# SiLU gate of the SSD branch (z projection): activation function, PSUM drain and scaling across ScalarE and VectorE

A Trainium2 kernel in raw Bass, reviewed for correctness before it was run.

## The reference

~~~python
import math
import jax, jax.numpy as jnp
from jax import lax
import numpy as np
D_MODEL = 2048
BATCH = 1
SEQ = 256
DEPTH = 1
DEC_BATCH = 8
DEC_SEQ = 1
PAST_LEN = 2048
PAGE_SIZE = 128
D_MIX = D_MODEL
W_LRU = D_MIX // 2
W_SSD = D_MIX - W_LRU
LRU_HEADS = 16
LRU_BLOCK = W_LRU // LRU_HEADS
LRU_C = 8.0
SSD_HEAD_DIM = 64
SSD_HEADS = W_SSD // SSD_HEAD_DIM
SSD_GROUPS = 2
SSD_HPG = SSD_HEADS // SSD_GROUPS
SSD_STATE = 128
SSD_CHUNK = 128
CONV_W = 4
SSD_CONV_DIM = W_SSD + 2 * SSD_GROUPS * SSD_STATE
IN_COLS = 2 * W_LRU + W_SSD + SSD_CONV_DIM + SSD_HEADS
D_FF = 5632
N_MOD = 9
EPS = 1e-6
kernel_name = "hymba_style_rglru_ssd_macaron_decoder_step"
def rmsnorm(x, g):
    xf = x.astype(jnp.float32)
    y = xf * lax.rsqrt(jnp.mean(xf * xf, axis=-1, keepdims=True) + EPS)
    return (y * g.astype(jnp.float32)).astype(x.dtype)
def modulate(h, shift, scale):
    return h * (1.0 + scale[:, None, :]) + shift[:, None, :]
def swiglu(h, w_up, w_down):
    g, u = jnp.split(h @ w_up, 2, axis=-1)
    return (jax.nn.silu(g) * u) @ w_down
def causal_conv(x, buf, w, b):
    T = x.shape[1]
    xp = jnp.concatenate([buf.astype(x.dtype), x], axis=1)
    y = b
    for k in range(CONV_W):
        y = y + w[k] * xp[:, k:k + T]
    return y, xp[:, xp.shape[1] - (CONV_W - 1):]
def rg_lru(x, h0, w_a, b_a, w_i, b_i, lam):
    Bsz, T, _ = x.shape
    xf = x.astype(jnp.float32)
    xb = xf.reshape(Bsz, T, LRU_HEADS, LRU_BLOCK)
    r = jax.nn.sigmoid(jnp.einsum('bthi,hij->bthj', xb, w_a).reshape(Bsz, T, W_LRU) + b_a)
    i = jax.nn.sigmoid(jnp.einsum('bthi,hij->bthj', xb, w_i).reshape(Bsz, T, W_LRU) + b_i)
    log_a = -LRU_C * r * jax.nn.softplus(-lam.astype(jnp.float32))
    a = jnp.exp(log_a)
    bt = jnp.sqrt(-jnp.expm1(2.0 * log_a)) * (i * xf)
    def combine(e1, e2):
        a1, b1 = e1
        a2, b2 = e2
        return a1 * a2, a2 * b1 + b2
    a_cum, b_cum = lax.associative_scan(combine, (a, bt), axis=1)
    h = a_cum * h0.astype(jnp.float32)[:, None, :] + b_cum
    return h, h[:, -1]
def ssd_scan(x, dt, A, Bm, Cm, h0):
    b, T = x.shape[0], x.shape[1]
    Lc = min(SSD_CHUNK, T)
    pad = (-T) % Lc
    if pad:
        padw = lambda t: jnp.pad(t, [(0, 0), (0, pad)] + [(0, 0)] * (t.ndim - 2))
        x, dt, Bm, Cm = padw(x), padw(dt), padw(Bm), padw(Cm)
    nc = (T + pad) // Lc
    G, E, P, N = SSD_GROUPS, SSD_HPG, SSD_HEAD_DIM, SSD_STATE
    x = x.reshape(b, nc, Lc, G, E, P)
    dt = dt.reshape(b, nc, Lc, G, E)
    Bm = Bm.reshape(b, nc, Lc, G, N)
    Cm = Cm.reshape(b, nc, Lc, G, N)
    dA_cs = jnp.cumsum(dt * A.reshape(G, E), axis=2)
    xdt = x * dt[..., None]
    diff = dA_cs[:, :, :, None] - dA_cs[:, :, None, :]
    causal = jnp.tril(jnp.ones((Lc, Lc), dtype=bool))[:, :, None, None]
    Lmat = jnp.exp(jnp.where(causal, diff, -jnp.inf))
    CB = jnp.einsum('bclgn,bcsgn->bclsg', Cm, Bm)
    M = CB[..., None] * Lmat
    y_diag = jnp.einsum('bclsge,bcsgep->bclgep', M, xdt)
    decay_last = jnp.exp(dA_cs[:, :, -1:] - dA_cs)
    states = jnp.einsum('bclgn,bclge,bclgep->bcgepn', Bm, decay_last, xdt)
    chunk_decay = jnp.exp(dA_cs[:, :, -1])
    def step(h, inp):
        s, d = inp
        return d[..., None, None] * h + s, h
    h_init = h0.astype(jnp.float32).reshape(b, G, E, P, N)
    hT, h_in = lax.scan(step, h_init, (jnp.moveaxis(states, 1, 0), jnp.moveaxis(chunk_decay, 1, 0)))
    h_in = jnp.moveaxis(h_in, 0, 1)
    y_off = jnp.einsum('bclgn,bcgepn,bclge->bclgep', Cm, h_in, jnp.exp(dA_cs))
    y = (y_diag + y_off).reshape(b, nc * Lc, SSD_HEADS, P)[:, :T]
    return y, hT.reshape(b, SSD_HEADS, P, N)
def hybrid_mixer(h, lru_h0, lru_buf0, ssm_h0, ssd_buf0, p):
    Bsz, T, _ = h.shape
    proj = h @ p['w_in']
    o1 = W_LRU
    o2 = o1 + W_LRU
    o3 = o2 + W_SSD
    o4 = o3 + SSD_CONV_DIM
    xl, gl, z, xbc, dt_raw = jnp.split(proj, [o1, o2, o3, o4], axis=-1)
    xl, lru_buf = causal_conv(xl, lru_buf0, p['lru_conv_w'], p['lru_conv_b'])
    hl, lru_hT = rg_lru(xl, lru_h0, p['lru_wa'], p['lru_ba'], p['lru_wi'], p['lru_bi'], p['lru_lambda'])
    out_l = hl * jax.nn.gelu(gl.astype(jnp.float32))
    xbc, ssd_buf = causal_conv(xbc, ssd_buf0, p['ssd_conv_w'], p['ssd_conv_b'])
    xbc = jax.nn.silu(xbc.astype(jnp.float32))
    xs, Bm, Cm = jnp.split(xbc, [W_SSD, W_SSD + SSD_GROUPS * SSD_STATE], axis=-1)
    dt = jax.nn.softplus(dt_raw.astype(jnp.float32) + p['ssd_dt_bias'].astype(jnp.float32))
    A = -jnp.exp(p['ssd_A_log'].astype(jnp.float32))
    xs4 = xs.reshape(Bsz, T, SSD_HEADS, SSD_HEAD_DIM)
    y, ssm_hT = ssd_scan(xs4, dt, A,
                         Bm.reshape(Bsz, T, SSD_GROUPS, SSD_STATE),
                         Cm.reshape(Bsz, T, SSD_GROUPS, SSD_STATE), ssm_h0)
    y = y + p['ssd_D'].astype(jnp.float32)[:, None] * xs4
    y = y.reshape(Bsz, T, W_SSD) * jax.nn.silu(z.astype(jnp.float32))
    y = rmsnorm(y, p['ssd_norm_g'])
    out = jnp.concatenate([out_l, y], axis=-1).astype(h.dtype) @ p['w_out']
    return out, (lru_hT, lru_buf, ssm_hT, ssd_buf)
def decoder_layer(x, c, lru_h0, lru_buf0, ssm_h0, ssd_buf0, p):
    mod = jax.nn.silu(c) @ p['w_ada'] + p['b_ada']
    sh1, sc1, g1, sh2, sc2, g2, sh3, sc3, g3 = jnp.split(mod, N_MOD, axis=-1)
    h = modulate(rmsnorm(x, p['g_ffn1']), sh1, sc1)
    x = x + 0.5 * g1[:, None, :] * swiglu(h, p['w_up1'], p['w_down1'])
    h = modulate(rmsnorm(x, p['g_mix']), sh2, sc2)
    o, new_state = hybrid_mixer(h, lru_h0, lru_buf0, ssm_h0, ssd_buf0, p)
    x = x + g2[:, None, :] * o
    h = modulate(rmsnorm(x, p['g_ffn2']), sh3, sc3)
    x = x + 0.5 * g3[:, None, :] * swiglu(h, p['w_up2'], p['w_down2'])
    return x, new_state
def setup_inputs(seed: int = 0) -> dict:
    key = jax.random.key(seed)
    ks = iter(jax.random.split(key, 48))
    f32 = jnp.float32
    nrm = lambda shape, s: jax.random.normal(next(ks), shape, f32) * s
    L = DEPTH
    u = jax.random.uniform(next(ks), (L, W_LRU), f32, 0.9, 0.999)
    a_base = u ** (1.0 / LRU_C)
    lru_lambda = jnp.log(a_base) - jnp.log1p(-a_base)
    dt0 = jnp.exp(jax.random.uniform(next(ks), (L, SSD_HEADS), f32, math.log(1e-3), math.log(1e-1)))
    ssd_dt_bias = dt0 + jnp.log(-jnp.expm1(-dt0))
    ssd_A_log = jnp.log(jax.random.uniform(next(ks), (L, SSD_HEADS), f32, 1.0, 16.0))
    return {
        'x_prompt': nrm((BATCH, SEQ, D_MODEL), 1.0),
        'x_sample': nrm((DEC_BATCH, DEC_SEQ, D_MODEL), 1.0),
        'c_prompt': nrm((BATCH, D_MODEL), 1.0),
        'c_sample': nrm((DEC_BATCH, D_MODEL), 1.0),
        'state_lru_h': nrm((L, DEC_BATCH, W_LRU), 0.5),
        'state_lru_conv': nrm((L, DEC_BATCH, CONV_W - 1, W_LRU), 1.0),
        'state_ssm': nrm((L, DEC_BATCH, SSD_HEADS, SSD_HEAD_DIM, SSD_STATE), 0.1),
        'state_ssd_conv': nrm((L, DEC_BATCH, CONV_W - 1, SSD_CONV_DIM), 1.0),
        'w_ada': nrm((L, D_MODEL, N_MOD * D_MODEL), 0.5 * D_MODEL ** -0.5),
        'b_ada': nrm((L, N_MOD * D_MODEL), 0.01),
        'g_ffn1': 1.0 + nrm((L, D_MODEL), 0.02),
        'w_up1': nrm((L, D_MODEL, 2 * D_FF), D_MODEL ** -0.5),
        'w_down1': nrm((L, D_FF, D_MODEL), D_FF ** -0.5),
        'g_mix': 1.0 + nrm((L, D_MODEL), 0.02),
        'w_in': nrm((L, D_MODEL, IN_COLS), D_MODEL ** -0.5),
        'lru_conv_w': nrm((L, CONV_W, W_LRU), CONV_W ** -0.5),
        'lru_conv_b': nrm((L, W_LRU), 0.01),
        'lru_wa': nrm((L, LRU_HEADS, LRU_BLOCK, LRU_BLOCK), LRU_BLOCK ** -0.5),
        'lru_ba': nrm((L, W_LRU), 0.01),
        'lru_wi': nrm((L, LRU_HEADS, LRU_BLOCK, LRU_BLOCK), LRU_BLOCK ** -0.5),
        'lru_bi': nrm((L, W_LRU), 0.01),
        'lru_lambda': lru_lambda,
        'ssd_conv_w': nrm((L, CONV_W, SSD_CONV_DIM), CONV_W ** -0.5),
        'ssd_conv_b': nrm((L, SSD_CONV_DIM), 0.01),
        'ssd_dt_bias': ssd_dt_bias,
        'ssd_A_log': ssd_A_log,
        'ssd_D': 1.0 + nrm((L, SSD_HEADS), 0.1),
        'ssd_norm_g': 1.0 + nrm((L, W_SSD), 0.02),
        'w_out': nrm((L, D_MIX, D_MODEL), D_MIX ** -0.5),
        'g_ffn2': 1.0 + nrm((L, D_MODEL), 0.02),
        'w_up2': nrm((L, D_MODEL, 2 * D_FF), D_MODEL ** -0.5),
        'w_down2': nrm((L, D_FF, D_MODEL), D_FF ** -0.5),
        'w_ada_f': nrm((D_MODEL, 2 * D_MODEL), 0.5 * D_MODEL ** -0.5),
        'b_ada_f': nrm((2 * D_MODEL,), 0.01),
        'g_final': 1.0 + nrm((D_MODEL,), 0.02),
    }
def reference(x_prompt, x_sample, c_prompt, c_sample, state_lru_h, state_lru_conv, state_ssm,
              state_ssd_conv, w_ada, b_ada, g_ffn1, w_up1, w_down1, g_mix, w_in, lru_conv_w,
              lru_conv_b, lru_wa, lru_ba, lru_wi, lru_bi, lru_lambda, ssd_conv_w, ssd_conv_b,
              ssd_dt_bias, ssd_A_log, ssd_D, ssd_norm_g, w_out, g_ffn2, w_up2, w_down2,
              w_ada_f, b_ada_f, g_final):
    xp, xs = x_prompt, x_sample
    bp = x_prompt.shape[0]
    dtp = x_prompt.dtype
    new_p = ([], [], [], [])
    new_s = ([], [], [], [])
    for l in range(DEPTH):
        p = {
            'w_ada': w_ada[l], 'b_ada': b_ada[l], 'g_ffn1': g_ffn1[l], 'w_up1': w_up1[l],
            'w_down1': w_down1[l], 'g_mix': g_mix[l], 'w_in': w_in[l],
            'lru_conv_w': lru_conv_w[l], 'lru_conv_b': lru_conv_b[l], 'lru_wa': lru_wa[l],
            'lru_ba': lru_ba[l], 'lru_wi': lru_wi[l], 'lru_bi': lru_bi[l],
            'lru_lambda': lru_lambda[l], 'ssd_conv_w': ssd_conv_w[l], 'ssd_conv_b': ssd_conv_b[l],
            'ssd_dt_bias': ssd_dt_bias[l], 'ssd_A_log': ssd_A_log[l], 'ssd_D': ssd_D[l],
            'ssd_norm_g': ssd_norm_g[l], 'w_out': w_out[l], 'g_ffn2': g_ffn2[l],
            'w_up2': w_up2[l], 'w_down2': w_down2[l],
        }
        xp, sp = decoder_layer(
            xp, c_prompt,
            jnp.zeros((bp, W_LRU), dtp),
            jnp.zeros((bp, CONV_W - 1, W_LRU), dtp),
            jnp.zeros((bp, SSD_HEADS, SSD_HEAD_DIM, SSD_STATE), dtp),
            jnp.zeros((bp, CONV_W - 1, SSD_CONV_DIM), dtp), p)
        xs, ss = decoder_layer(xs, c_sample, state_lru_h[l], state_lru_conv[l], state_ssm[l],
                               state_ssd_conv[l], p)
        for j in range(4):
            new_p[j].append(sp[j])
            new_s[j].append(ss[j])
    def final(x, c):
        shf, scf = jnp.split(jax.nn.silu(c) @ w_ada_f + b_ada_f, 2, axis=-1)
        return modulate(rmsnorm(x, g_final), shf, scf)
    y_prompt = final(xp, c_prompt).astype(x_prompt.dtype)
    y_sample = final(xs, c_sample).astype(x_sample.dtype)
    lru_h_prompt = jnp.stack(new_p[0]).astype(state_lru_h.dtype)
    lru_conv_prompt = jnp.stack(new_p[1]).astype(state_lru_conv.dtype)
    ssm_prompt = jnp.stack(new_p[2]).astype(state_ssm.dtype)
    ssd_conv_prompt = jnp.stack(new_p[3]).astype(state_ssd_conv.dtype)
    lru_h_sample = jnp.stack(new_s[0]).astype(state_lru_h.dtype)
    lru_conv_sample = jnp.stack(new_s[1]).astype(state_lru_conv.dtype)
    ssm_sample = jnp.stack(new_s[2]).astype(state_ssm.dtype)
    ssd_conv_sample = jnp.stack(new_s[3]).astype(state_ssd_conv.dtype)
    return (y_prompt, y_sample, lru_h_prompt, lru_conv_prompt, ssm_prompt, ssd_conv_prompt,
            lru_h_sample, lru_conv_sample, ssm_sample, ssd_conv_sample)
_drawn_inputs = setup_inputs
def setup_inputs(seed=0):
    import zlib
    import numpy as np
    out = dict(_drawn_inputs(seed))
    spreads = {}
    factors = {'g_ffn1': 8.0,
     'lru_ba': 34.135,
     'lru_bi': 8.0,
     'ssd_conv_b': 3.297,
     'ssd_D': 30.303,
     'ssd_norm_g': 64.0,
     'g_ffn2': 22.539,
     'b_ada_f': 4.318,
     'g_final': 8.594}
    for name, (base, spread) in spreads.items():
        noise = np.random.default_rng([zlib.crc32(name.encode()), seed]).standard_normal(out[name].shape)
        drawn = base * np.exp(spread * noise) if base else spread * noise
        out[name] = __import__('jax').numpy.asarray(drawn.astype(out[name].dtype))
    for name, factor in factors.items():
        out[name] = (out[name] * factor).astype(out[name].dtype)
    return out
~~~

## The kernel before

This version passed the check below.

Parts that the change does not touch are left out, as marked.

~~~python
from contextlib import ExitStack, contextmanager
import concourse.bass as bass
from concourse import mybir
F32 = mybir.dt.float32
F32R = mybir.dt.float32r
ALU = mybir.AluOpType
ACT = mybir.ActivationFunctionType
AX_X = mybir.AxisListType.X
P = 128
D = 2048
KD = D // P
NT = 256
NB = 8
COLS = NT + NB
FF = 5632
KF = FF // P
NCHUNK = 2
KC = KF // NCHUNK
UPS = KC // 2
DNS = KD // 2
W = 1024
KW = W // P
NHEAD = 16
NSTATE = 128
CW = 4
CONV_C = W + 2 * 2 * NSTATE
KX = CONV_C // P
IN_COLS = 2 * W + W + CONV_C + NHEAD
EPS = 1e-6
PAIR = 256
PIECE = 4 * PAIR
CPAD = CW - 1 + NT + NB * CW
COUT = CPAD - (CW - 1)
# ... lines 34 to 36 left out
S_XBC = S_FF1 + NCHUNK * (UPS + DNS)
S_DT = S_XBC + 1
S_LRU = S_XBC + KX // 4 + 1
S_Z = S_LRU + KW // 2
S_OUT = S_Z + KW // 4
S_FF2 = S_OUT + KD // 4
S_END = S_FF2 + NCHUNK * (UPS + DNS)
Z_SLOTS = (2, 4, 5, 7)
NORM_STEPS = (S_FF1, S_XBC, S_FF2)
PIECES = {
# ... lines 47 to 50 left out
WIDE = {"full": PAIR, "down": PAIR, "dt": P}
# ... lines 52 to 73 left out
ROW_AT, ROW_COPIES, ROW_TILES, ROWS = packed(blocks_of_rows())
C_TILES = -(-(9 * KD) // P)
OUT_BLOCKS = [
# ... lines 77 to 80 left out
N_ROWB = -(-(ROW_TILES - C_TILES) // 4)
OTHER_ROWS = 16 * (len([c for c in ROW_COPIES if c[2] >= C_TILES]) + 3)
OUT_AT, OUT_COPIES, OUT_TILES, OUT_ROWS = packed(OUT_BLOCKS)
# ... lines 84 to 102 left out
def build(nc, ins, outs):
    with ExitStack() as ctx:
        def sb(name, shape, dt=F32):
            return ctx.enter_context(nc.sbuf_tensor(name, shape, dt))
        def sem(name):
            return ctx.enter_context(nc.semaphore(name))
# ... lines 109 to 127 left out
        samp = sb("samp", [P, KD, NB])
        silu_g = sb("silu_g", [P, 2, COLS])
        ntile = sb("ntile", [P, 4, NT])
        heads_row = sb("heads_row", [1, 3 * NHEAD])
# ... lines 132 to 155 left out
        (xbc, out_l, cin, cfull, cval, xdt, xdec, btok, cbm, s0, s0t, state, spread_b, spread_c,
         gates_w, th, rec, dA, spt, sp2, sp3, sp4, lam2, half_b, exp_a, cst, decl, tot, cdf, dfeat,
         dts_f, dcs_f, xsdt, zs) = layout([
            ("xbc", [P, KX, COLS], F32),
            ("out_l", [P, KW, COLS], F32),
# ... lines 161 to 172 left out
            ("dts_f", [P, KW, NB], F32), ("dcs_f", [P, KW, NB], F32), ("xsdt", [P, KW, NB], F32),
            ("zs", [P, KW, NB], F32)])
        diag, prod_even = (ntile[:, 2 * a:2 * a + 2, :].rearrange("p a n -> p (a n)")
                      .rearrange("p (b n) -> p b n", n=NSTATE) for a in (0, 1))
        prod = [prod_even, part2.rearrange("p a n -> p (a n)")[:, 0:512].rearrange("p (b n) -> p b n", n=NSTATE)]
        gel, aa = silu_g, part
        dtq = part2[:, 0, :]
        dexp = sumsq[0:NB, :, 0:P].rearrange("p a (b h) -> p a b h", h=NHEAD)
# ... lines 181 to 183 left out
        main = ctx.enter_context(nc.psum_tensor("main", [P, 4, 512], F32))
        b4, b5, b6, b7 = (ctx.enter_context(nc.psum_tensor(f"b{n}", [P, 512], F32))
                          for n in range(4, 8))
        w_landed = [sem(f"w_landed{j}") for j in range(4)]
        ada_landed = [sem(f"ada_landed{j}") for j in range(2)]
        first_landed = [sem(f"first_landed{j}") for j in range(4)]
        hi_done, lo_done = sem("hi_done"), sem("lo_done")
        piece_used = sem("piece_used")
        drained = [sem("drained_even"), sem("drained_odd")]
        ada_used, ada_copied = sem("ada_used"), sem("ada_copied")
        ada_turned, mod_ready = sem("ada_turned"), sem("mod_ready")
        act_ready = sem("act_ready")
        consts_ready = sem("consts_ready")
        c_rows, x_rows, other_rows = sem("c_rows"), sem("x_rows"), sem("other_rows")
        rows_turned, rows_placed, c_ready = sem("rows_turned"), sem("rows_placed"), sem("c_ready")
        heads_spread = sem("heads_spread")
        sumsq_ready, sumsq_spread, std_ready = sem("sumsq_ready"), sem("sumsq_spread"), sem("std_ready")
        aff_ready, hhi_ready, h_ready = sem("aff_ready"), sem("hhi_ready"), sem("h_ready")
        act_chain, dve_chain, pool_chain = sem("act_chain"), sem("dve_chain"), sem("pool_chain")
        dt_turned, cs_spread, dt_exp, dA_ready = sem("dt_turned"), sem("cs_spread"), sem("dt_exp"), sem("dA_ready")
        abs_ready, decl_sub, decl_ready, dexp_ready = sem("abs_ready"), sem("decl_sub"), sem("decl_ready"), sem("dexp_ready")
        samp_spread, samp_placed = sem("samp_spread"), sem("samp_placed")
        mix_init, gates_zero, gates_in = sem("mix_init"), sem("gates_zero"), sem("gates_in")
        hist_ready, captured = sem("hist_ready"), sem("captured")
        conv0_ready, conv_ready, xbc_ready = sem("conv0_ready"), sem("conv_ready"), sem("xbc_ready")
        prep_turned, prep_done = sem("prep_turned"), sem("prep_done")
        st_made, st_placed = sem("st_made"), sem("st_placed")
        bc_made, d_ready, e_ready, cexp_raw, m_ready = (sem(n) for n in (
            "bc_made", "d_ready", "e_ready", "cexp_raw", "m_ready"))
        y_made, y_placed = sem("y_made"), sem("y_placed")
        gate_made, gate_taken, decay_tanh, decay_ready, sqrt_ready, hl_ready, out_l_ready, ix_ready = (
            sem(n) for n in ("gate_made", "gate_taken", "decay_tanh", "decay_ready", "sqrt_ready",
                             "hl_ready", "out_l_ready", "ix_ready"))
        diag_ready, diag_spread, spread_done = sem("diag_ready"), sem("diag_spread"), sem("spread_done")
        st_in = [sem(f"st_in{i}") for i in range(4)]
        st_out = [sem(f"st_out{i}") for i in range(4)]
        st_new, st_prod, st_sum = sem("st_new"), sem("st_prod"), sem("st_sum")
        sz_ready = sem("sz_ready")
        out_turned, out_rows_ready, stored = sem("out_turned"), sem("out_rows_ready"), sem("stored")
        y_turned = sem("y_turned")
        y_rows_even, y_rows_odd = sem("y_rows_even"), sem("y_rows_odd")
        h_captured, xdt_ready = sem("h_captured"), sem("xdt_ready")
        w_up = [ins[n][0].rearrange("(k p) n -> p k n", p=P) for n in ("w_up1", "w_up2")]
        w_down = [ins[n][0].rearrange("(k p) n -> p k n", p=P) for n in ("w_down1", "w_down2")]
        w_in = ins["w_in"][0].rearrange("(k p) n -> p k n", p=P)
        w_out = ins["w_out"][0].rearrange("(k p) n -> p k n", p=P)
        w_ada = ins["w_ada"][0].rearrange("(k p) n -> p k n", p=P)
        w_ada_f = ins["w_ada_f"].rearrange("(k p) n -> p k n", p=P)
        ssm_in = ins["state_ssm"][0].rearrange("b (t q) p n -> t (q p) b n", q=2)
        ssm_out = outs["ssm_sample"][0].rearrange("b (t q) p n -> t (q p) b n", q=2)
        def rows_of(name):
            a = ins[name]
            flat = {1: "a -> (a)", 2: "a b -> (a b)", 3: "a b c -> (a b c)",
                    4: "a b c d -> (a b c d)"}[len(a.shape)]
            return (a if len(a.shape) == 1 else a.rearrange(flat)).rearrange("(r p) -> r p", p=P)
        def smallcol(name, n, at=0):
            return small[:, ROW_AT[name] + at:ROW_AT[name] + at + n]
        g_of = {n: smallcol(n, KD) for n in ("g_ffn1", "g_mix", "g_ffn2", "g_final")}
        plan = []
        def ffn_plan(f, s, e, o, vec, up_vecs, down_vecs):
            for c in range(NCHUNK):
                n = up_vecs[c]
                plan.append(("up", s, n, 4, vec, e, o, (f, c, 0)))
                plan.append(("up", s + 4 * n, UPS - 4 * n, 1, None, e + 4 * n, o + 4 * n, (f, c, 4 * n)))
                vec += n
                s, e, o = s + UPS, e + UPS, o + UPS
                done = 4 * down_vecs[c]
                if done:
                    plan.append(("down", s, 1, 4, vec, e, o, (f, c, 0)))
                plan.append(("down", s + done, (DNS - done) // 2, 2, None,
                             e + done // 2, o + done // 2, (f, c, done)))
# ... lines 255 to 269 left out
        E_DT = [g[5] for g in plan if g[0] == "dt"][0]
        XBC_AT = [(g[1], g[5], g[6]) for g in plan if g[0] == "xbc"]
        Z_AT = [(g[1], g[5], g[6]) for g in plan if g[0] == "z"]
        XL_AT = [(g[1], g[5]) for g in plan if g[0] == "lru"]
        DRAIN_GL = [g[6] for g in plan if g[0] == "lru"][0]
        AFF_FINAL = 2 * (KD + 1) + KW + (KD + 1) + 1
        HHI_FINAL = 2 * (KD + 1) + 2 * KW + (KD + 1)
        PIECE_KIND = {"up": "full", "down": "down", "dt": "dt", "xbc": "full", "lru": "full",
# ... lines 278 to 334 left out
        def cin_filled(idx):
            _, par, before = pair_of_conv(idx)
            return drained[par], before + 1
        def conv_params(idx, j):
            if idx < 6:
# ... lines 340 to 473 left out
        def _(act):
            ch = Chain(act, act_chain)
            A = nc.scalar.activation
# ... lines 477 to 493 left out
            def norm_std(n, width):
                act.wait_ge(sumsq_spread, n)
                A(rstd[:, :], b6[:, 0:COLS], ACT.Sqrt, bias=eps[:, 0:1], scale=1.0 / width).then_inc(std_ready, 1)
            def norm_hi(shift, a0, s, inserts):
                act.wait_ge(aff_ready, a0 + 1)
# ... lines 499 to 508 left out
            act.wait_ge(consts_ready, 1)
            A(cT[:, :, 0:9], small[:, 0:9 * KD].rearrange("p (r k) -> p k r", k=KD), ACT.Silu).then_inc(c_ready, 1)
            row_copies(act, False, other_rows)
            for n, name in enumerate(("ssd_dt_bias", "ssd_A_log", "ssd_D")):
# ... lines 513 to 517 left out
            def conv_first(idx):
                step, par, before = pair_of_conv(idx)
                r = idx % 2
                act.wait_ge(piece_used, 8 * step + (8 if par else 4))
                if idx < 2:
                    act.wait_ge(mix_init, 1)
                else:
                    act.wait_ge(captured, idx - 1)
                    act.wait_ge(conv_ready, 2 * (idx - 1))
                A(cin[:, r, :, CW - 1:SAMP0], main[:, 2 * par:2 * par + 2, 0:NT], ACT.Copy)
                A(windows(r)[:, :, :, CW - 1], main[:, 2 * par:2 * par + 2, NT:COLS], ACT.Copy).then_inc(drained[par], 1)
                act.wait_ge(drained[par], before + 1)
                act.wait_ge(hist_ready, idx + 1)
                if idx:
                    act.wait_ge(conv_ready, 2 * idx)
                for j in range(2):
                    w, b = conv_params(idx, j)
                    A(cfull[:, j, :], cin[:, r, j, 0:COUT], ACT.Identity, bias=b,
                      scale=w(0)).then_inc(conv0_ready, 1)
            def xbc_silu(idx):
                act.wait_ge(conv_ready, 2 * (idx + 1))
                A(xbc[:, 2 * idx:2 * idx + 2, :], cval[:, :, :], ACT.Silu).then_inc(xbc_ready, 1)
            def item_exp(k):
                act.wait_ge(d_ready, k + 1)
# ... lines 542 to 544 left out
            def gate_tanh(t):
# ... lines 546 to 548 left out
                for gt, bank in ((0, b4), (1, b7)):
                    A(th[:, gt, t % 2, :], bank[:, 0:COLS], ACT.Tanh, bias=half_b[:, gt, t:t + 1],
                      scale=0.5).then_inc(gate_taken, 1)
            def state_load(n):
                t, bs = item_place(n)
# ... lines 554 to 566 left out
            def act_tasks(kind, t, j):
                u = 4 * t + j
                if kind == "dt" and j == 3:
                    act.wait_ge(piece_used, 8 * S_DT + 8)
                    A(dtq, main[:, 0, 0:COLS], ACT.Copy).then_inc(drained[0], 1)
                    conv_first(1)
                    act.wait_ge(gates_zero, 1)
# ... lines 574 to 578 left out
                if kind == "xbc":
# ... lines 580 to 587 left out
                    if u == 5:
                        act.wait_ge(abs_ready, 1)
                        A(sp3[:, :], sp2[:, :], ACT.Exp, scale=-1.0)
                        A(exp_a[:, :], heads[:, 1, :], ACT.Exp).then_inc(dt_exp, 1)
                    if u == 9:
# ... lines 593 to 615 left out
                    if 15 <= r <= 22:
                        item_exp(r - 7)
                if kind == "lru":
                    if j == 1:
                        conv_first(6 + t)
                    if j >= 2:
                        gate_tanh(2 * t + j - 2)
                    if j == 3:
                        act.wait_ge(gate_taken, 4 * (t + 1))
                        for h in range(2):
                            A(th[:, 0, h, :], th[:, 0, h, :], ACT.Tanh, bias=lam2[:, 2 * t + h:2 * t + h + 1],
                              scale=lam2[:, 2 * t + h:2 * t + h + 1]).then_inc(decay_tanh, 1)
                if (kind == "lru" and j == 0 and t) or (kind == "z" and u == 0):
                    q = t - 1 if kind == "lru" else 3
                    act.wait_ge(piece_used, 8 * (S_LRU + q) + 8)
                    if q:
                        act.wait_ge(out_l_ready, q)
                    A(gel[:, :, :], main[:, 2:4, 0:COLS], ACT.Gelu_apprx_tanh).then_inc(drained[1], 1)
                    act.wait_ge(decay_ready, q + 1)
                    A(th[:, 0, :, :], th[:, 0, :, :], ACT.Sqrt).then_inc(sqrt_ready, 1)
                if kind == "lru" and j < 2:
                    spread_copy(2 * t + j, (spread_b, spread_c)[j][:, :, :])
                if kind == "z" and u == 7:
                    act.wait_ge(piece_used, 8 * S_OUT - 2)
                    for k in range(4):
                        A(h_hi[:, k, :], out_l[:, k, :], ACT.Copy).then_inc(hhi_ready, 1)
                if kind == "z" and u in Z_SLOTS:
                    p_ = Z_SLOTS.index(u)
                    par = p_ % 2
                    act.wait_ge(piece_used, 8 * Z_AT[p_ // 2][0] + (8 if par else 4))
                    act.wait_ge(out_l_ready, 4)
                    if p_:
                        act.wait_ge(sz_ready, p_)
                    A(silu_g[:, :, :], main[:, 2 * par:2 * par + 2, 0:COLS], ACT.Silu).then_inc(drained[par], 1)
                if kind == "z" and u == 7:
                    norm_std(3, W)
                    for k in range(4, KW):
                        A(h_hi[:, k, :], out_l[:, k, :], ACT.Copy).then_inc(hhi_ready, 1)
                    act.wait_ge(piece_used, 8 * S_OUT)
                    for k in range(KW):
                        act.wait_ge(aff_ready, 2 * 17 + k + 1)
                        A(h_hi[:, KW + k, :], xbc[:, k, :], ACT.Copy).then_inc(hhi_ready, 1)
                if kind == "out":
                    if u == 2:
                        act.wait_ge(out_turned, 2)
                        A(outrow[:, 0:4, :], b5[:, :].rearrange("p (a n) -> p a n", n=P), ACT.Copy)
                        A(outrow[:, 4, :], b6[:, 0:P], ACT.Copy).then_inc(out_rows_ready, 1)
                        act.wait_ge(out_rows_ready, 1)
                        for name, r, tile, at, m in OUT_COPIES:
                            dst = outs[name].rearrange({3: "a b c -> (a b c)", 4: "a b c d -> (a b c d)"}[
                                len(outs[name].shape)]).rearrange("(r p) -> r p", p=P)
                            act.dma_start(dst[r:r + m, :], outrow[at:at + m, tile, :]).then_inc(stored, 16)
                        act.wait_ge(prep_done, 3)
                        act.dma_start(outs["ssm_prompt"][0, 0].rearrange("(t q) p n -> (q p) t n", q=2),
                                      s0[:, :, :]).then_inc(stored, 16)
                if kind == "out" and u == 15:
                    hi_piece(S_FF2, 3, "full")
                    norm_std(4, D)
                    norm_hi(SH3, 2 * 17 + KW, S_FF2, {})
            for n, seg in enumerate(plan):
                kind, s_first, count, per, vec0, _, _, what = seg
                nxt = last_kind(n)
                for i, last in turns(act, seg, peel_first=n == 0, peel_last=differs(n)):
                    for k in range(per):
                        s, e_, o_, par = at_step(seg, i, k)
                        follows = nxt if last and k == per - 1 else PIECE_KIND[kind]
                        for j in range(4):
                            pieces_ahead(s, j, PIECE_KIND[kind], follows)
                            if kind == "up" and j == 1:
                                act.wait_ge(piece_used, s * 8 + 4)
                                act.wait_ge(drained[1], o_)
                                A(silu_g[:, :, :], main[:, 0:2, 0:COLS], ACT.Silu).then_inc(drained[0], 1)
                            if kind not in ("up", "down"):
                                act_tasks(kind, what or 0, j)
# ... lines 690 to 696 left out
            for q in range(KW + 2):
# ... lines 698 to 706 left out
                A(yrows[:, :, q * PAIR:(q + 1) * PAIR],
                  main[:, q % 4, :].rearrange("p (c n) -> p c n", c=2), ACT.Copy).then_inc(y_rows_even, 1)
            act.wait_ge(y_turned, KW + 1)
            A(ysrow[:, :], b7[:, 0:P], ACT.Copy).then_inc(y_rows_even, 1)
        @block.vector
        def _(dve):
            ch = Chain(dve, dve_chain)
            TT, TS, STT = dve.tensor_tensor, dve.tensor_scalar, dve.scalar_tensor_tensor
# ... lines 715 to 738 left out
            def make_gain(vec, name):
                dve.wait_ge(mod_ready, vec + 1)
                ch.link(STT(gain[:, :, :], mods[:, vec, :, :], 1.0,
                            g_of[name].unsqueeze(2).to_broadcast([P, KD, 9]), ALU.add, ALU.mult))
            def make_gate(vec, factor):
# ... lines 744 to 749 left out
            def norm(n, shift, a0, h0, s, inserts):
# ... lines 751 to 754 left out
                def lo(k):
                    dve.wait_ge(hhi_ready, a0 + 2 + k)
                    STT(h_lo[:, k, 0:NT], ntile[:, k % 4, :], mods[:, shift, k, 0:1],
                        h_hi[:, k, 0:NT].bitcast(F32), ALU.add, ALU.subtract).then_inc(h_ready, 1)
                for k in range(KD):
                    if k >= 4:
                        dve.wait_ge(h_ready, h0 + k - 3)
                    STT(ntile[:, k % 4, :], x[:, k, 0:NT], gain[:, k, 0:1], rstd[:, 0:NT],
                        ALU.mult, ALU.mult).then_inc(aff_ready, 1)
                    if k == 1:
# ... lines 765 to 770 left out
                lo(KD - 1)
            def add_branch(s, par, before, n0, squares):
                dve.wait_ge(piece_used, s)
                ps = main[:, 2 * par:2 * par + 2, :]
                for h in range(2):
                    xt = x[:, bass.ds(n0 + h, 1), 0:NT]
                    STT(xt, ps[:, h:h + 1, 0:NT], gate[:, bass.ds(n0 + h, 1), 0:1].rearrange("p a b -> p (a b)"),
                        xt, ALU.mult, ALU.add)
                xs = x[:, bass.ds(n0, 2), :]
                TT(part[:, :, NT:COLS], ps[:, :, NT:COLS], gate[:, bass.ds(n0, 2), 1:9],
                   ALU.mult).then_inc(drained[par], 1)
                dve.wait_ge(drained[par], before + 1)
                ch.link(TT(xs[:, :, NT:COLS], xs[:, :, NT:COLS], part[:, :, NT:COLS], ALU.add))
                if squares:
# ... lines 785 to 815 left out
            def conv_taps(idx):
# ... lines 817 to 822 left out
                for w in (1, 2):
                    for j in range(2):
# ... lines 825 to 827 left out
                        tap, _ = conv_params(idx, j)
                        mark = ch.add(STT(cfull[:, j, :], cin[:, r, j, w:w + COUT], tap(w),
                                          cfull[:, j, :], ALU.mult, ALU.add))
                        marks = [mark] if j == 0 and w == 1 else marks + [mark]
                ch.wait()
                for j in range(2):
                    tap, _ = conv_params(idx, j)
                    STT(cval[:, j, 0:NT], cin[:, r, j, 3:3 + NT], tap(3), cfull[:, j, 0:NT], ALU.mult, ALU.add)
                    win = cfull[:, j, SAMP0 - 0:SAMP0 + 4 * NB - 3:4]
                    STT(cval[:, j, NT:COLS], windows(r)[:, j, :, 3], tap(3), win,
                        ALU.mult, ALU.add).then_inc(conv_ready, 1)
            def halves(dst, src_of):
# ... lines 840 to 871 left out
            def item_y(k):
                c, t = k // 8, k % 8
                dve.wait_ge(y_made, k + 1)
                v = xbc[:, t, c * P:(c + 1) * P]
                STT(v, v, dfeat[:, t:t + 1], b6[:, 0:P], ALU.mult, ALU.add).then_inc(y_placed, 1)
            def make_diag(n):
                q, cc = n // 2, n % 2
# ... lines 879 to 889 left out
            def dve_tasks(kind, t, j, s, o_, e_):
# ... lines 891 to 893 left out
                if kind == "xbc":
                    if j in (1, 3) and u != 3:
                        conv_taps(2 * t + j // 2)
                    if u == 4:
# ... lines 898 to 903 left out
                        ch.link(TS(spt[:, 48:56], smallcol("lru_lambda", KW), -1.0, None, ALU.mult))
                        STT(sp2[:, :], spt[:, :], -1.0, spt[:, :], ALU.mult, ALU.max).then_inc(abs_ready, 1)
                    if u == 5:
                        dve.wait_ge(dt_exp, 1)
# ... lines 908 to 912 left out
                        for odd in (15, 13, 11, 9, 7, 5, 3):
                            ch.link(STT(sp4[:, :], sp4[:, :], 1.0 / odd, sp3[:, :], ALU.add, ALU.mult))
                        ch.link(STT(sp4[:, :], sp4[:, :], 1.0, sp2[:, :], ALU.add, ALU.mult))
                        ch.link(TS(spt[:, :], spt[:, :], 0.0, None, ALU.max))
                        ch.link(STT(spt[:, :], sp4[:, :], 2.0, spt[:, :], ALU.mult, ALU.add))
                        TS(lam2[:, :], spt[:, 48:56], 2.0, None, ALU.mult)
                        TS(half_b[:, 0, :], smallcol("lru_ba", KW), 0.5, None, ALU.mult)
                        TS(half_b[:, 1, :], smallcol("lru_bi", KW), 0.5, None, ALU.mult)
                        STT(dA[:, :, :], spt[:, 0:48].rearrange("p (c h) -> p c h", c=3), -1.0,
                            exp_a[:, :].unsqueeze(1).to_broadcast([P, 3, NHEAD]), ALU.mult, ALU.mult).then_inc(dA_ready, 1)
                    if u == 8:
# ... lines 924 to 978 left out
                if (kind == "lru" and t) or kind == "z":
                    q = t - 1 if kind == "lru" else 3
                    if j == 1 and (kind == "lru" or t == 0):
                        dve.wait_ge(sqrt_ready, q + 1)
                        ch.link(TT(th[:, 0, :, :], th[:, 0, :, :], rec[:, :, :], ALU.mult))
                        ch.link(TT(th[:, 0, :, :], th[:, 0, :, :], th[:, 1, :, :], ALU.mult))
                        for h in range(2):
                            ch.add(dve.tensor_tensor_scan(rec[:, h, 0:NT], aa[:, h, 0:NT], th[:, 0, h, 0:NT],
                                                          0.0, ALU.mult, ALU.add))
                        h0v = smallcol("state_lru_h", NB * KW).rearrange("p (b t) -> p t b", t=KW)[:, 2 * q:2 * q + 2, :]
                        ch.link(TT(rec[:, :, NT:COLS], aa[:, :, NT:COLS], h0v, ALU.mult))
                        TT(rec[:, :, NT:COLS], rec[:, :, NT:COLS], th[:, 0, :, NT:COLS], ALU.add).then_inc(hl_ready, 1)
                        dve.wait_ge(hl_ready, q + 1)
                        dve.wait_ge(drained[1], DRAIN_GL + q + 1)
                        TT(out_l[:, 2 * q:2 * q + 2, :], gel[:, :, :], rec[:, :, :], ALU.mult).then_inc(out_l_ready, 1)
                if kind == "lru" and u or kind == "z" and u == 0:
                    sum_item(u - 1 if kind == "lru" else 15)
                if kind == "lru" and j == 3:
                    dve.wait_ge(decay_tanh, 2 * t + 2)
                    if t:
                        dve.wait_ge(h_captured, t)
                        dve.wait_ge(out_l_ready, t)
                    ch.link(TS(rec[:, :, :], th[:, 0, :, :], 1.0, None, ALU.add))
                    ch.link(dve.reciprocal(rec[:, :, :], rec[:, :, :]))
                    TS(aa[:, :, :], rec[:, :, :], 2.0, -1.0, ALU.mult, ALU.add).then_inc(decay_ready, 1)
                    STT(th[:, 1, :, :], th[:, 1, :, :], 1.0, cval[:, :, :], ALU.add, ALU.mult).then_inc(ix_ready, 1)
                def out_l_lo(k):
                    dve.wait_ge(hhi_ready, 2 * 17 + k + 1)
                    TT(h_lo[:, k, :], out_l[:, k, :], h_hi[:, k, :].bitcast(F32), ALU.subtract).then_inc(h_ready, 1)
                if kind == "z" and u == 7:
                    for k in range(4):
                        out_l_lo(k)
                if kind == "z" and u in Z_SLOTS:
                    p_ = Z_SLOTS.index(u)
                    par = p_ % 2
                    if p_ == 0:
                        dve.wait_ge(sumsq_spread, 2)
                        ch.link(dve.memset(sumsq[:, :, :], 0.0))
                    dve.wait_ge(drained[par], Z_AT[p_ // 2][1 + par] + 1)
                    dve.wait_ge(y_placed, 8 + 2 * p_ + 2)
                    v = xbc[:, 2 * p_:2 * p_ + 2, 0:NT]
                    dve.tensor_copy(zs[:, 2 * p_:2 * p_ + 2, :], silu_g[:, :, NT:COLS])
                    TT(v, v, silu_g[:, :, 0:NT], ALU.mult).then_inc(sz_ready, 1)
                    dve.wait_ge(sz_ready, p_ + 1)
                    ch.link(TT(part2[:, :, 0:NT], v, v, ALU.mult))
                    ch.link(TT(sumsq[:, :, 0:NT], sumsq[:, :, 0:NT], part2[:, :, 0:NT], ALU.add))
                if kind == "z" and u == 7:
                    dve.wait_ge(st_sum, 16)
                    ys = xbc[:, 0:KW, NT:COLS]
                    ch.link(TT(ys, ys, dfeat[:, :].unsqueeze(2).to_broadcast([P, KW, NB]), ALU.mult))
                    ch.link(TT(ys, ys, samp[:, 0:KW, :], ALU.add))
                    ch.link(TT(ys, ys, zs[:, :, :], ALU.mult))
                    ch.link(TT(samp[:, 0:KW, :], ys, ys, ALU.mult))
                    dve.tensor_reduce(sumsq[:, 0, NT:COLS], samp[:, 0:KW, :].rearrange("p t b -> p b t"),
                                      AX_X, ALU.add).then_inc(sumsq_ready, 1)
                    dve.wait_ge(std_ready, 3)
                    mark = ch.add(dve.reciprocal(rstd[:, :], rstd[:, :]))
                    for k in range(4, KW):
                        out_l_lo(k)
                    ch.wait(mark)
                    for k in range(KW + 1):
                        if k < KW:
                            STT(xbc[:, k, :], xbc[:, k, :], smallcol("ssd_norm_g", 1, k), rstd[:, :],
                                ALU.mult, ALU.mult).then_inc(aff_ready, 1)
                        if k:
                            dve.wait_ge(hhi_ready, 2 * 17 + KW + k)
                            TT(h_lo[:, KW + k - 1, :], xbc[:, k - 1, :], h_hi[:, KW + k - 1, :].bitcast(F32),
                               ALU.subtract).then_inc(h_ready, 1)
                    make_gate(G2, 1.0)
                    ch.link(dve.memset(sumsq[:, :, :], 0.0))
                if kind == "out" and j in (1, 3):
                    par = j // 2
                    add_branch(8 * (S_OUT + t) + (8 if par else 4), par, (e_, o_)[par], 2 * (2 * t + par), True)
                if kind == "out" and u == 15:
                    dve.memset(part2[:, 0, 0:1], 0.0).then_inc(sumsq_ready, 1)
                    lo_piece(S_FF2, 2, "full")
                    lo_piece(S_FF2, 3, "full")
                    make_gain(SC3, "g_ffn2")
                    norm(4, SH3, 2 * 17 + KD, 3 * KD, S_FF2, {})
            for n, seg in enumerate(plan):
                kind, s_first, count, per, vec0, _, _, what = seg
                nxt = last_kind(n)
                squares = kind == "down" and what[1] == NCHUNK - 1
                if kind == "down" and what[2] == 0 and what[1] == 0:
                    make_gate(G1 if what[0] == 0 else G3, 0.5)
# ... lines 1064 to 1072 left out
                for i, last in turns(dve, seg, peel_first=n == 0, peel_last=differs(n), chain=ch, links=links):
                    for k in range(per):
                        s, e_, o_, par = at_step(seg, i, k)
                        follows = nxt if last and k == per - 1 else PIECE_KIND[kind]
                        for j in range(4):
                            pieces_ahead(s, j, PIECE_KIND[kind], follows)
                            if kind == "up" and j == 3:
# ... lines 1080 to 1082 left out
                                dve.wait_ge(piece_used, s * 8 + 8)
                                dve.wait_ge(drained[0], e_ + 1)
                                dve.wait_ge(act_ready, done)
                                TT(part[:, :, :], silu_g[:, :, :], main[:, 2:4, 0:COLS],
                                   ALU.mult).then_inc(drained[1], 1)
                                dve.wait_ge(drained[1], o_ + 1)
                                hi = act_hi[:, bass.ds(pair * 2, 2), :]
                                ch.link(TS(hi, part[:, :, :], 1.0, None, ALU.mult))
                                TT(act_lo[:, bass.ds(pair * 2, 2), :], part[:, :, :], hi.bitcast(F32),
                                   ALU.subtract).then_inc(act_ready, 1)
                            if kind == "down" and j == 3:
                                n0 = i * (2 * per) + 2 * (what[2] + k)
                                add_branch(s * 8 + 8, par, (e_, o_)[par], n0, squares)
                            if kind not in ("up", "down"):
                                dve_tasks(kind, what or 0, j, s, o_, e_)
# ... lines 1098 to 1112 left out
            def y_odd(q):
                dve.wait_ge(y_turned, q + 1)
                dve.tensor_copy(yrows[:, :, q * PAIR:(q + 1) * PAIR],
                                main[:, q % 4, :].rearrange("p (c n) -> p c n", c=2)).then_inc(y_rows_odd, 1)
            for k in range(KD):
                if k >= 4:
                    dve.wait_ge(y_turned, (k - 4) // 2 + 1)
                STT(ntile[:, k % 4, :], x[:, k, 0:NT], gain[:, k, 0:1], rstd[:, 0:NT],
                    ALU.mult, ALU.mult).then_inc(aff_ready, 1)
                if k % 4 == 2 and k >= 6:
# ... lines 1123 to 1125 left out
        def _(pe):
            MM = nc.tensor.matmul
# ... lines 1128 to 1152 left out
            def sumsq_total(n):
                pe.wait_ge(sumsq_ready, n)
                MM(b6[:, 0:COLS], ones[:, :], sumsq[:, 0, :], start=True, stop=False)
                MM(b6[:, 0:COLS], ones[:, :], sumsq[:, 1, :], start=False, stop=True).then_inc(sumsq_spread, 1)
            def piece(s, m, kind, par, h_base=None, act_base=None, before=None, in_act=False):
                pe.wait_ge(lo_done, s * 8 + (m + 1))
                if before is not None and not (isinstance(before, int) and before == 0):
                    pe.wait_ge(drained[par], before)
                wide = WIDE[kind]
                group = PIECES[kind] if kind != "full" else PIECES[kind][4 * (m // 4):4 * (m // 4) + 4]
                at = sum(group[:m % 4 if kind == "full" else m])
                total = sum(group)
                for kk in range(PIECES[kind][m]):
# ... lines 1166 to 1171 left out
                    for half in range(wide // P):
                        cols = slice(kk * wide + half * P, kk * wide + half * P + P)
                        out = main[:, 2 * par + half, 0:COLS]
                        wh, wl = w_hi[:, m % 4, cols], w_lo[:, m % 4, cols]
                        MM(out, wh, hi[:, k, :], start=k == 0, stop=False)
# ... lines 1177 to 1291 left out
            def pe_tasks(kind, t, j, e_):
                u = 4 * t + j
                if kind == "xbc":
                    if u == 4:
                        pe.wait_ge(drained[0], E_DT + 1)
                        pe.wait_ge(std_ready, 2)
                        turn(b6[:, 0:P], dtq[:, 0:P])
# ... lines 1299 to 1347 left out
            for n, seg in enumerate(plan):
# ... lines 1349 to 1359 left out
                for i, last in turns(pe, seg, peel_first=n == 0):
                    for k in range(per):
                        s, e_, o_, par = at_step(seg, i, k)
                        for j in range(4):
                            if vec0 is not None:
                                ada_product(i + vec0, 4 * k + j)
                            for m in (2 * j, 2 * j + 1):
# ... lines 1367 to 1371 left out
                                else:
                                    par_m, first = par, m == 0
                                piece(s, m, pk, par_m, h_base if m < 4 else None,
                                      act_base, (e_, o_)[par_m] if first else None, kind == "down")
# ... lines 1376 to 1391 left out
_INS = ["x_prompt", "x_sample", "c_prompt", "c_sample", "state_lru_h", "state_lru_conv", "state_ssm",
# ... lines 1393 to 1396 left out
_OUTS = [("y_prompt", (1, NT, D)), ("y_sample", (NB, 1, D)), ("lru_h_prompt", (1, 1, W)),
# ... lines 1398 to 1401 left out
def kernel(**inputs):
# ... lines 1403 to 1408 left out
    for name in _INS:
        a = _np.ascontiguousarray(inputs[name])
        arrays[f"in_{name}"] = a
        ins[name] = nc.dram_tensor(f"in_{name}", a.shape, _mybir.dt.from_np(a.dtype), kind="ExternalInput").ap()
    for name, shape in _OUTS:
        outs[name] = nc.dram_tensor(f"out_{name}", shape, _mybir.dt.float32, kind="ExternalOutput").ap()
# ... lines 1415 to 1418 left out
~~~

## The change

The z gate is rebuilt from the identity silu(z) = 0.5·z·(1 + tanh(z/2)), so ScalarE evaluates Tanh, a function the neighbouring RG-LRU gates already use, instead of Silu. ScalarE writes tanh(z/2) into `silu_g` and signals `z_tanh`. VectorE then forms (tanh + 1)·z straight from PSUM, which is twice the SiLU, and frees the bank pair. The missing factor of one half is folded into the two multiplications that apply the gate, one for the prompt columns and one for the sample columns.

~~~diff
--- before.py
+++ after.py
@@ -217,9 +217,9 @@
         diag_ready, diag_spread, spread_done = sem("diag_ready"), sem("diag_spread"), sem("spread_done")
         st_in = [sem(f"st_in{i}") for i in range(4)]
         st_out = [sem(f"st_out{i}") for i in range(4)]
         st_new, st_prod, st_sum = sem("st_new"), sem("st_prod"), sem("st_sum")
-        sz_ready = sem("sz_ready")
+        z_tanh, sz_ready = sem("z_tanh"), sem("sz_ready")
         out_turned, out_rows_ready, stored = sem("out_turned"), sem("out_rows_ready"), sem("stored")
         y_turned = sem("y_turned")
         y_rows_even, y_rows_odd = sem("y_rows_even"), sem("y_rows_odd")
         h_captured, xdt_ready = sem("h_captured"), sem("xdt_ready")
@@ -645,9 +645,9 @@
                     act.wait_ge(piece_used, 8 * Z_AT[p_ // 2][0] + (8 if par else 4))
                     act.wait_ge(out_l_ready, 4)
                     if p_:
                         act.wait_ge(sz_ready, p_)
-                    A(silu_g[:, :, :], main[:, 2 * par:2 * par + 2, 0:COLS], ACT.Silu).then_inc(drained[par], 1)
+                    A(silu_g[:, :, :], main[:, 2 * par:2 * par + 2, 0:COLS], ACT.Tanh, scale=0.5).then_inc(z_tanh, 1)
                 if kind == "z" and u == 7:
                     norm_std(3, W)
                     for k in range(4, KW):
                         A(h_hi[:, k, :], out_l[:, k, :], ACT.Copy).then_inc(hhi_ready, 1)
@@ -1013,22 +1013,25 @@
                     par = p_ % 2
                     if p_ == 0:
                         dve.wait_ge(sumsq_spread, 2)
                         ch.link(dve.memset(sumsq[:, :, :], 0.0))
+                    dve.wait_ge(z_tanh, p_ + 1)
+                    STT(silu_g[:, :, :], silu_g[:, :, :], 1.0, main[:, 2 * par:2 * par + 2, 0:COLS],
+                        ALU.add, ALU.mult).then_inc(drained[par], 1)
                     dve.wait_ge(drained[par], Z_AT[p_ // 2][1 + par] + 1)
                     dve.wait_ge(y_placed, 8 + 2 * p_ + 2)
                     v = xbc[:, 2 * p_:2 * p_ + 2, 0:NT]
                     dve.tensor_copy(zs[:, 2 * p_:2 * p_ + 2, :], silu_g[:, :, NT:COLS])
-                    TT(v, v, silu_g[:, :, 0:NT], ALU.mult).then_inc(sz_ready, 1)
+                    STT(v, v, 0.5, silu_g[:, :, 0:NT], ALU.mult, ALU.mult).then_inc(sz_ready, 1)
                     dve.wait_ge(sz_ready, p_ + 1)
                     ch.link(TT(part2[:, :, 0:NT], v, v, ALU.mult))
                     ch.link(TT(sumsq[:, :, 0:NT], sumsq[:, :, 0:NT], part2[:, :, 0:NT], ALU.add))
                 if kind == "z" and u == 7:
                     dve.wait_ge(st_sum, 16)
                     ys = xbc[:, 0:KW, NT:COLS]
                     ch.link(TT(ys, ys, dfeat[:, :].unsqueeze(2).to_broadcast([P, KW, NB]), ALU.mult))
                     ch.link(TT(ys, ys, samp[:, 0:KW, :], ALU.add))
-                    ch.link(TT(ys, ys, zs[:, :, :], ALU.mult))
+                    ch.link(STT(ys, ys, 0.5, zs[:, :, :], ALU.mult, ALU.mult))
                     ch.link(TT(samp[:, 0:KW, :], ys, ys, ALU.mult))
                     dve.tensor_reduce(sumsq[:, 0, NT:COLS], samp[:, 0:KW, :].rearrange("p t b -> p b t"),
                                       AX_X, ALU.add).then_inc(sumsq_ready, 1)
                     dve.wait_ge(std_ready, 3)
~~~

## The check

The check is the build for the chip, then a run in the instruction-level simulator with its race detector on. The run must end, and the outputs must be finite and agree with the reference within bounds. The ways it can end:

A. it passes
B. a data race: two accesses to the same memory (SBUF, PSUM or DRAM) that nothing orders, a PSUM bank conflict among them
C. a semaphore race: a wait that different increments can meet, or an increment or clear that is not ordered with a wait and can change what the wait sees
D. deadlock or hang: instructions wait on each other for ever, whether the build finds the cycle, the simulator stops, or the run times out
E. NaN or inf turns up in an output or on the way
F. wrong values: finite, but they differ from the reference by more than the check allows
G. a read of memory that was never written or still holds another tile's data, or an access out of bounds
H. the build refuses the kernel: no space, an operand or instruction that the hardware rules do not allow, or a check of the builder such as low-precision accumulation
I. the chip stops the program with an error

## The review, before the run

**Release of the PSUM pair (most exposed).** `drained[par]` used to be raised by the ScalarE read of `main`. Now VectorE raises it on `STT(silu_g, silu_g, 1.0, main[...], ALU.add, ALU.mult)`. That instruction follows `dve.wait_ge(z_tanh, p_ + 1)`, and `z_tanh` is raised by the Tanh, so both reads of the pair precede the release. PE's writes reach VectorE through `piece_used`, the Tanh and `z_tanh`. PE waits on `drained` before the first piece of a group.

**Counts.** Each of the four z slots still gives one `drained[par]` increment: p_ = 0, 2 for even and p_ = 1, 3 for odd. `Z_AT[p_ // 2][1 + par] + 1` and PE's `(e_, o_)[par_m]` therefore keep their values. `z_tanh` rises 1 to 4 and is awaited at 1 to 4. The slots are selected by Python values, so no runtime loop repeats them.

**Change of incrementing engine.** The last earlier ScalarE increments are `conv_first(9)` on even and the fourth Gelu on odd. Both precede the Tanh in ScalarE order, so `z_tanh` orders them before VectorE's increment. The p_ = 2 increment needs PE pieces 8 to 11, which PE issues only after its wait for p_ = 0. No wait can be met by two unordered increments.

**Deadlock.** Number the z pieces 0 to 15, two per slot u. The explicit tail pieces (`lo_piece(S_FF2, 2, ...)`, `lo_piece(S_FF2, 3, ...)`) suggest that weights are prepared four pieces ahead, so VectorE at slot u needs PE through piece 2u+1.
- Piece 8 waits for the p_ = 0 drain, at VectorE u = 2, which needs PE through piece 5.
- Piece 12 waits for the p_ = 1 drain, at u = 4, which needs piece 9.
- The first out piece waits for p_ = 2, at u = 5, which needs piece 11.
- The second out group waits for p_ = 3, at u = 7, which needs piece 15.

Every requirement lies before the piece it unblocks. At u = 7 VectorE runs `out_l_lo(0..3)` before the gate. ScalarE writes those `h_hi` copies before its last Tanh, after `8 * S_OUT - 2`, so that order closes too. The omitted PE and VectorE tasks are the remaining uncertainty, but they would have to reach at least a slot ahead to form a cycle.

**`silu_g` reuse.** It is also `gel`. ScalarE waits for `out_l_ready` 4 before the first Tanh and for `sz_ready` p_ before each later one. VectorE's new in-place write and both its reads come before that `sz_ready`. The FF2 Silu write comes after the mixer's norm chain.

**Same-engine read after write.** The Trainium skill's VectorE page says the pipeline drain does not make this safe. `dve.wait_ge(drained[par], ...)` stands between the STT and the reads of `silu_g`, and now waits on VectorE's own increment. `zs` is copied before the STT that raises `sz_ready`, which VectorE waits for.

**Operands.** The new STT has one PSUM input, `main`, and one SBUF input. The skill's PSUM page allows VectorE at most one PSUM tensor input. Shapes are [128, 2, 264] on all sides, with exact in-place output. Tanh with a scale and no bias follows the form of the existing `ACT.Exp, scale=-1.0`. One more semaphore leaves 98 named, below the 256 on the core, of which some are reserved.

**Bank conflict.** ScalarE has finished with the pair before VectorE starts, and PE is held off until the release. No two engines meet in a bank.

**Numerics.** `silu_g` holds 2·silu(z). The prompt gets `v * 0.5 * silu_g`. The sample copy `zs` carries the same factor 2 and gets `STT(ys, ys, 0.5, zs, ...)`. Both halves are applied before the squares enter `sumsq`, so the RMS norm and its epsilon see the true values. Cancellation in 1 + tanh for negative z costs about 1e-7 absolute in fp32. All 264 columns are written before they are read.

Least trust: VectorE becoming the releasing engine for `main` at u = 4, because some slot tasks are not visible.

A 0.92, B 0.02, C 0.015, D 0.02, E 0.003, F 0.012, G 0.002, H 0.006, I 0.002
Forecast: A.

## The result

The version passed the check.

## Which parts matter

Each of these was run through the same check:

- the change without its part at lines 649 to 649 (from `A(silu_g[:, :, :], main[:, 2 * par:2 * par + 2, 0:COLS], ACT.Silu).the`) of the kernel before: deadlocked ("DeadlockException: Deadlock detected! / simulate(): machine quiescent with 43 timeline(s) still parked — deadlock: /   core 0 I-1017: parked on SemWait { wait: SyncWait { sync_type: semaphore, id: 111, ant_name: Some("lo_done"), wait_mode: sem_ge_imm, wait_value: Some(378), wait_reg: None }, receive_overhead_ns: 0 }")
- the change without its part at lines 1017 to 1017 (from `dve.wait_ge(drained[par], Z_AT[p_ // 2][1 + par] + 1)`) of the kernel before: deadlocked ("DeadlockException: Deadlock detected! / simulate(): machine quiescent with 42 timeline(s) still parked — deadlock: /   core 0 I-1017: parked on SemWait { wait: SyncWait { sync_type: semaphore, id: 111, ant_name: Some("lo_done"), wait_mode: sem_ge_imm, wait_value: Some(378), wait_reg: None }, receive_overhead_ns: 0 }")

## Why

**The handshake is a pair, and both halves are needed.** ScalarE now writes tanh(z/2) and raises `z_tanh`. VectorE waits with `dve.wait_ge(z_tanh, p_ + 1)`, reads `main`, and raises `drained[par]`. Two runs take one half away, and both deadlock.

- **Without the ScalarE edit,** the old Silu still raises `drained[par]`, and nothing in the program raises `z_tanh`. VectorE reaches its wait for `z_tanh` at 1 in the first z slot, u = 2, and cannot pass it. All of its later work stands behind that wait, including the later weight pieces, the first z gate and the three z gates still to come.
- **Without the VectorE insertion,** ScalarE raises only `z_tanh`, and nobody raises `drained[par]` for the z slots. VectorE reaches `dve.wait_ge(drained[par], Z_AT[p_ // 2][1 + par] + 1)` at the same slot. The next visible even-bank increment in code order is the z slot p_ = 2, removed as well. After it comes `add_branch` in the out phase, which VectorE itself would have to issue later.

Both messages show the same symptom, a wait for `lo_done` at 378. That is 8·47 + 2. From the constants, UPS = 11, DNS = 8 and S_Z = S_FF1 + 46, so if S_FF1 is 0, step 47 is the second z step. A VectorE stopped early in the z phase fits a `lo_done` that stays below that value. The body of `lo_piece` is left out, and the message does not name the waiting engine. The printed wait is therefore the consequence, not the place of the fault.

**The bank pair.** PE may write the pair again only after `drained[par]`. The increment sits on the STT that reads `main`, and that STT follows `z_tanh`, raised by the Tanh that read it first. One increment covers both readers. Raising `drained[par]` from ScalarE right behind the Tanh as well would let PE in while VectorE still reads z, and would raise the count twice per slot (not run).

**The counts.** Each of the four slots still raises `drained[par]` once, so no threshold elsewhere had to move. `z_tanh` goes from 1 to 4 and is awaited at 1 to 4.

**`silu_g`.** From the second z slot on, ScalarE's Tanh overwrites it after `act.wait_ge(sz_ready, p_)`; the first Tanh waits for `out_l_ready` at 4 instead. VectorE's in-place STT, the copy to `zs` and the prompt multiply all come no later than that increment. The existing wait on `drained[par]` now also orders the STT before VectorE's own reads of its result. Raising `drained` on an instruction behind that wait would leave VectorE waiting for its own later increment (not run).

**The numbers.** 0.5·z·(1 + tanh(z/2)) equals silu(z). `silu_g` holds twice that, and the 0.5 appears once on the prompt path and once on the sample path.

The check says little about those two factors. `sumsq` and `rstd` are per column, and the RMS norm that follows divides out any constant factor on a column, except through EPS = 1e-6. Forgetting one 0.5, or both, might well have stayed within the bounds (not run).

**Not settled.** The runs show that the ScalarE edit and the VectorE insertion must go together. They do not isolate the 0.5 factors, the place of the `drained` increment, or the claim that the deadlock margins hold at the later slots other than by the one passing run.

## On a chip

The pass leaves open how accurate (1 + tanh)·z is with the chip's own Tanh table when z is strongly negative and the sum cancels. The Trainium skill's page "ScalarE: Activation LUTs" describes such functions as piecewise cubics, with a budget of 4 ULP for tanh. No run on a chip is shown, and none shows any gain in time.

## The review in hindsight

The forecast of A was right. What decided it was following `drained[par]` to its new owner. The review saw that the STT waits for `z_tanh`, so one increment releases the bank for both readers. It also saw that four slots still give one increment each, so every old threshold stays valid. The two deadlocked runs fit that reading, since either half of the handshake alone leaves VectorE at a wait nobody meets.

The deadlock section leaned on an inferred four-piece lead, because the helper is left out. The review worded the lead as a suggestion and marked the omitted tasks as the remaining uncertainty, which was fair. With that lead, VectorE would have prepared pieces 8 and 9 by u = 2, which is `lo_done` at 378 if S_FF1 is 0 and each piece counts once. The parked wait at 378 suggests that the lead is shorter than the review inferred.

One point in the numerics was too short. It noted that the norm sees true values, but not that a per-column norm would nearly hide a missing 0.5. So the check is weak evidence for that part.

## What to carry to other kernels

When the last reader of a PSUM bank moves to another engine, move the release increment to that reader and give the first reader a new semaphore that the second one waits on. Edit both engines together: each half left alone deadlocked here. Recount increments per slot so that existing thresholds still hold. The wait printed in a deadlock may lie far downstream, so look for the wait whose increment the program no longer contains.
